# A change to a kernel

A Trainium2 kernel in raw Bass. Each change is traced through the code before it is run; then its result is given, and at the end why.

## The inputs

From the reference program:

~~~python
D_MODEL = 1024
BATCH = 1
SEQ = 256
DEPTH = 1
CHUNK = 64
N_META = 16
BLOCK = math.gcd(N_META, CHUNK)
N_MIXERS = 2
N_LAYERS_A = (DEPTH + N_MIXERS - 1) // N_MIXERS
N_LAYERS_B = DEPTH // N_MIXERS
EPS = 1e-6
D_FF = 2816
A_HEADS = 8
A_DK = D_MODEL // 2 // A_HEADS
A_DV = D_MODEL // A_HEADS
A_CONV = 4
A_QK = A_HEADS * A_DK
A_V = A_HEADS * A_DV
A_COLS = 2 * A_QK + 2 * A_V + 2 * A_HEADS
B_HEADS = 8
B_DK = 128
B_DV = D_MODEL // B_HEADS
B_F = B_HEADS * B_DK
B_I = B_HEADS * B_DV
B_COLS = 2 * B_F + 2 * B_I
DEPTH_2 = 2
N_A_LAYERS = DEPTH_2 // 2
N_B_LAYERS = DEPTH_2 - N_A_LAYERS
NEG_INF = -1e30
GDN_QK_HEADS = 8
GDN_V_HEADS = 16
GDN_HEAD_DIM = 128
GDN_QK_DIM = GDN_QK_HEADS * GDN_HEAD_DIM
GDN_V_DIM = GDN_V_HEADS * GDN_HEAD_DIM
GDN_CONV_DIM = 2 * GDN_QK_DIM + GDN_V_DIM
GDN_IN_DIM = GDN_CONV_DIM + GDN_V_DIM + 2 * GDN_V_HEADS
GDN_CONV_WIDTH = 4
GDN_CHUNK = 64
SWA_Q_HEADS = 16
SWA_KV_HEADS = 4
SWA_GROUP = SWA_Q_HEADS // SWA_KV_HEADS
SWA_WINDOW = 128
def setup_inputs(seed=0):
    out = dict(first_inputs(seed))
    for name, value in second_inputs(seed + 1).items():
        if name != "x":
            out[name + "_2"] = value
    return out
def setup_inputs(seed=0):
    import zlib
    import numpy as np
    out = dict(_drawn_inputs(seed))
    spreads = {}
    factors = {'a_conv_b': 3.451,
     'a_norm_w_2': 4.205,
     'a_out_norm_w_2': 6.774,
     'kv_norm_w_2': 8.0,
     'b_norm_w_2': 8.0,
     'b_sinks_2': 197.091,
     'ffn_norm_w_2': 4.184,
     'ffn_conv_b_2': 4.063,
     'final_norm_w_2': 22.533,
     'rel_bias_table_2': 3.201}
    for name, (base, spread) in spreads.items():
        noise = np.random.default_rng([zlib.crc32(name.encode()), seed]).standard_normal(out[name].shape)
        drawn = base * np.exp(spread * noise) if base else spread * noise
        out[name] = jnp.asarray(drawn.astype(out[name].dtype))
    for name, factor in factors.items():
        out[name] = (out[name] * factor).astype(out[name].dtype)
    return out
~~~

## The kernel

This version passes the check below. Parts that the changes do not touch are left out, as marked.

~~~python
from contextlib import ExitStack
import concourse.bass as bass
import numpy as np
from concourse import mybir
F32 = mybir.dt.float32
F32R = mybir.dt.float32r
ALU = mybir.AluOpType
ACT = mybir.ActivationFunctionType
AX = mybir.AxisListType
P = 128
D = 1024
DC = D // P
SEQ = 256
META = 16
TM = SEQ + META
FF = 2816
FC = FF // P
EPS = 1e-6
# ... lines 19 to 21 left out
GDN_V = 16
# ... lines 23 to 27 left out
SLOTS = 4
TILES = 8
MEMSETS = 6
VEC = {}
# ... lines 32 to 36 left out
    VEC[_name] = _at
    _at += _n
VECS = _at
C_ID, C_NEVER, C_HALF = 0, P, 2 * P
# ... lines 41 to 56 left out
class Steps:
    def __init__(self, sem, names):
        self.sem, self.names, self.at = sem, list(names), 0
    def prime(self, eng):
        eng.sem_inc(self.sem, len(self.names))
    def done(self, instruction, name):
        assert self.names[self.at % len(self.names)] == name, (self.names[self.at % len(self.names)], name)
        self.at += 1
        instruction.then_inc(self.sem, 1)
    def past(self, name):
        return self.sem, len(self.names) + self.names.index(name) + 1
    def wait(self, eng, it, name, back=0):
        n = len(self.names)
        eng.wait_ge(self.sem, (it + (1 - back)) * n + self.names.index(name) + 1)
class Stage:
    def __init__(self, name, weights, iters, units, banks, T, rhs, off=0, look=None, wide=None):
        self.name, self.weights, self.iters, self.units = name, weights, iters, units
        self.banks, self.T, self.rhs, self.off = banks, T, rhs, off
        self.look = look if look is not None else len(banks)
        self.groups = 1 + max(g for u in units for g, _ in u)
        self.first_k = {g: min(k for u in units for q, k in u if q == g) for g in range(self.groups)}
        self.last_k = {g: max(k for u in units for q, k in u if q == g) for g in range(self.groups)}
        self.unit_of = {g: max(n for n, u in enumerate(units) if any(q == g for q, _ in u)) for g in range(self.groups)}
# ... lines 80 to 86 left out
def whole(groups, ks=DC):
# ... lines 88 to 96 left out
def program(nc, a):
    with ExitStack() as ctx:
        def sem(name):
            return ctx.enter_context(nc.semaphore(name))
# ... lines 101 to 119 left out
        H = sb("H", [P, DC, TM])
        xreg_size = 2 * DC * TM * 4
        xreg = region(xreg_size)
        raw = [sb(f"raw{i}", [P, TILES, P]) for i in range(SLOTS)]
        WH = [sb(f"wh{i}", [P, TILES, P], F32R) for i in range(SLOTS)]
        WL = [sb(f"wl{i}", [P, TILES, P], F32R) for i in range(SLOTS)]
        vec = sb("vec", [P, VECS])
# ... lines 127 to 129 left out
        R = row("R")
        RC = row("RC", (P, 4))
        ACC = row("ACC")
        TP = [row(f"tp{i}", (P, 3 + TM)) for i in range(2)]
        scratch = sb("scratch", [P, 2])
# ... lines 135 to 143 left out
        SQB, CV, SG, PR, SC = (buf[i:i + 2] for i in range(0, 10, 2))
# ... lines 145 to 148 left out
        gains = {n: vec[:, VEC[n]:VEC[n] + DC] for n in ("g0", "g1", "g2", "g3", "g4", "g5", "ga", "gkv", "gb", "gf0",
                                                        "gf1", "gfin")}
        def v(name, i):
            return vec[:, VEC[name] + i:VEC[name] + i + 1] if isinstance(i, int) else vec[:, bass.ds(VEC[name] + i, 1)]
        ident = cst[:, C_ID:C_ID + P]
        eps = scratch[:, 0:1]
        bank = [ctx.enter_context(nc.psum_tensor(f"bank{i}", [P, 512], F32)) for i in range(8)]
        AH, AL = carve(big, big_size, AH=([P, FC, TM], F32R), AL=([P, FC, TM], F32R))
        YG, SQ = carve(ext, ext_size, YG=([P, DC, TM], F32), SQ=([P, DC, TM], F32))
# ... lines 158 to 162 left out
        X, A = (XH, XL), (AH, AL)
# ... lines 164 to 171 left out
        up1 = stage("up1", a["w_up1"], 11, up_units, [0, 1, 2, 3], TM, X, wide=[4, 5, 6, 7])
# ... lines 173 to 209 left out
        down4 = stage("down4", a["w_down4"], 4, down_units, [2, 3], SEQ, A)
        for st in stages:
            st.pool_lo = {3} if st in (up3, up4) else set()
        for s, t in zip(stages, stages[1:]):
            s.next = t
        stages[-1].next = None
        s_raw = [sem(f"s_raw{i}") for i in range(SLOTS)]
        s_hi = [sem(f"s_hi{i}") for i in range(SLOTS)]
# ... lines 218 to 225 stand in the diff
        s_h = sem("s_h")
        s_xh, s_xl = sem("s_xh"), sem("s_xl")
        s_sq, s_ss = sem("s_sq"), sem("s_ss")
# ... lines 229 to 235 stand in the diff
        def unit_done(eng, st, it, u):
            eng.wait_ge(s_pe[u % SLOTS], turn(st, it, u) + 2)
        def group_done(eng, st, it, g):
            unit_done(eng, st, it, len(st.units) - 1 if st.opening(it) else st.unit_of[g])
        def group(st, it, g):
            return st.g0 + it * st.groups + g
        def evacuated(eng, st, it, g):
            eng.wait_ge(s_ev, group(st, it, g) + 5)
        def warm(eng, func):
            eng.activation(scratch[:, 1:2], scratch[:, 0:1], func)
        def load_opening(eng, st, u):
            s = u % SLOTS
            eng.wait_ge(s_lo[s], turn(st, 0, u) + 1)
            eng.dma_start(raw[s][:, :, :].rearrange("p (g k) m -> p g k m", g=4),
                          st.weights[0].rearrange("p (g k) m -> p g k m", g=4)[:, :, 2 * u:2 * u + 2, :]
                          ).then_inc(s_raw[s], 16)
        def load_pairs(eng, st, u):
            s = u % SLOTS
            eng.wait_ge(s_lo[s], turn(st, 0, u) + 1)
            eng.dma_start(raw[s][:, :, :].rearrange("p (g k) m -> p g (k m)", g=2),
                          st.weights[u % 2].rearrange("p (g k) m -> p g (k m)", g=2)[:, :, 4 * (u // 2) * P:
                                                                                     4 * (u // 2 + 1) * P]
                          ).then_inc(s_raw[s], 16)
        def run_dma(eng):
            for st in stages:
# ... lines 261 to 268 left out
                if st is mqk:
                    for n in range(2 * SLOTS):
                        eng.wait_ge(s_lo[n % SLOTS], turn(st, n // SLOTS, n % SLOTS) + 1)
                        eng.dma_start(raw[n % SLOTS][:, :, :], st.weights[n % 2, :, n // 2 * DC:n // 2 * DC + DC, :]
                                      ).then_inc(s_raw[n % SLOTS], 16)
# ... lines 274 to 279 left out
                with eng.Fori(int(st.wide is not None), st.iters) as it:
                    for u, tiles in enumerate(st.units):
                        s, n = u % SLOTS, len(tiles)
                        eng.wait_ge(s_lo[s], turn(st, it, u) + 1)
                        eng.dma_start(raw[s][:, 0:n, :], st.weights[bass.ds(it, 1), :, st.at[u]:st.at[u] + n, :]
                                      .rearrange("i p n m -> p (i n) m")).then_inc(s_raw[s], 16)
        def split_hi(eng, st, it, u):
            s, n = u % SLOTS, len(st.units[u])
            k = turn(st, it, u)
            eng.wait_ge(s_raw[s], (k + 1) * 16)
            eng.wait_ge(s_pe[s], k + 1)
            eng.activation(WH[s][:, 0:n, :], raw[s][:, 0:n, :], ACT.Copy).then_inc(s_hi[s], 1)
        def split_lo(eng, st, it, u):
            s, n = u % SLOTS, len(st.units[u])
            eng.wait_ge(s_hi[s], turn(st, it, u) + 1)
            eng.tensor_tensor(WL[s][:, 0:n, :], raw[s][:, 0:n, :], WH[s][:, 0:n, :].bitcast(F32),
                              ALU.subtract).then_inc(s_lo[s], 1)
# ... lines 297 to 307 left out
        def walk(eng, kind, st, c, hooks):
            U = len(st.units)
            todo = order(c, kind)
            lags = [item[0] for item in todo if item != "split"]
            def opening():
# ... lines 313 to 316 left out
                for u in range(U):
                    for item in todo:
                        if item != "split" and u >= item[0]:
                            item[1](eng, 0, u - item[0])
            def body(it, last, first):
                for u in range(U):
                    n = u + SLOTS
                    if first and kind in ("dve", "pool") and u in hooks:
# ... lines 325 to 330 stand in the diff
                                split(eng, kind, st, it + 1, n - U)
                            elif st.next is not None:
# ... lines 333 to 338 stand in the diff
                            item[1](eng, it - 1, u - item[0] + U)
            start = 0
            if st.wide is not None:
                opening()
                start = 1
            elif st.iters > 1 and (hooks or max(lags) > 0):
                body(0, False, True)
                start = 1
            if st.iters - 1 > start:
                with eng.Fori(start, st.iters - 1) as it:
                    body(it, False, False)
            body(st.iters - 1, True, st.iters == 1)
            for u in range(U, U + max(lags)):
                for item in todo:
                    if item != "split" and u - item[0] < U:
                        item[1](eng, st.iters - 1, u - item[0])
# ... lines 355 to 365 stand in the diff
                        eng.matmul(out, WL[u][:, 2 * g + j, :], xh, start=False, stop=False)
                    eng.wait_ge(s_xl, n.x0 + k + 1)
                    for g in range(G):
                        mm = eng.matmul(bank[st.wide[g]][:, 0:T], WH[u][:, 2 * g + j, :], xl, start=False,
                                        stop=k == DC - 1)
                mm.then_inc(s_pe[u], 1)
        def psum(st, it, g):
            c0 = g % 2 * SEQ if st in (gout0, mout0, so0) else 0
            return bank[st.bank_of(it, g)][:, c0:c0 + st.T]
        def multiply_unit(eng, st, it, u, rhs_wait=None, ahead=False):
            (hi, lo), t0, T, s = st.rhs, st.off, st.T, u % SLOTS
            eng.wait_ge(s_lo[s], turn(st, it, u) + 2)
# ... lines 378 to 389 left out
        def keep_warm(eng, n):
            for _ in range(n):
                eng.matmul(bank[7][:, 0:P], mean[:, :], ones[:, :], start=True, stop=True)
        def multiply(eng, st, hooks=None, rhs_wait=None):
# ... lines 394 to 398 left out
            if st.wide is not None:
# ... lines 400 to 404 left out
                eng.wait_ge(s_cst, 16)
# ... lines 406 to 425 left out
        class Root(Norm):
# ... lines 427 to 430 left out
            def stat(self, eng):
                for i, t in enumerate(self.at):
                    mm = eng.matmul(self.col[:, i:i + 1], ACC[:, t:t + P], mean[:, 0:1], start=True, stop=True)
                mm.then_inc(s_st, 1)
            def root(self, eng):
                eng.wait_ge(s_st, self.i)
                eng.activation(RC[:, 0:len(self.at)], self.col, ACT.Sqrt, bias=eps, scale=1.0).then_inc(s_rt, 1)
            def inverse(self, eng):
                eng.wait_ge(s_rt, self.i)
                eng.reciprocal(RC[:, 0:len(self.at)], RC[:, 0:len(self.at)]).then_inc(s_rc, 1)
# ... lines 441 to 447 stand in the diff
        def norm_before(gain, T, h_from):
            o = Root(3, T)
            o.gain, o.T, o.off, o.h = gain, T, TM - T, h_from
            o.x0, n_x[0] = n_x[0], n_x[0] + DC
            o.sq, n_sq[0] = n_sq[0], n_sq[0] + DC
            o.ss, n_ss[0] = n_ss[0], n_ss[0] + DC - 1
            o.r, n_r[0] = n_r[0], n_r[0] + 1
            def high(eng, c):
                o.h(eng, c)
                eng.activation(XH[:, c, 0:T], H[:, c, o.off:TM], ACT.Identity, bias=0.0,
                               scale=gains[gain][:, c:c + 1]).then_inc(s_xh, 1)
            def square(eng, c):
                o.h(eng, c)
                eng.activation(SQ[:, c, 0:T], H[:, c, o.off:TM], ACT.Square).then_inc(s_sq, 1)
            def act(eng):
                for c in range(DC):
                    high(eng, c)
                    square(eng, c)
            def low(eng, c):
                o.h(eng, c)
                eng.wait_ge(s_xh, o.x0 + c + 1)
                eng.scalar_tensor_tensor(XL[:, c, 0:T], H[:, c, o.off:TM], gains[gain][:, c:c + 1],
                                         XH[:, c, 0:T].bitcast(F32), ALU.mult, ALU.subtract).then_inc(s_xl, 1)
            def add(eng, c):
                if c == 0:
                    return
                eng.wait_ge(s_sq, o.sq + c + 1)
                if c > 1:
                    eng.wait_ge(s_ss, o.ss + c - 1)
                eng.tensor_tensor(ACC[:, 0:T], (SQ[:, 0, 0:T] if c == 1 else ACC[:, 0:T]), SQ[:, c, 0:T],
                                  ALU.add).then_inc(s_ss, 1)
            def pe(eng):
                eng.wait_ge(s_ss, o.ss + DC - 1)
                o.stat(eng)
            def copy(eng):
                o.spread_done(eng)
                eng.activation(R[:, 0:T], bank[3][:, 0:T], ACT.Copy).then_inc(s_r, 1)
            def rstd(eng):
                o.root(eng)
                copy(eng)
            o.copy = copy
            o.high, o.square, o.act, o.low, o.add, o.pe, o.rstd = high, square, act, low, add, pe, rstd
            o.ready = lambda eng: eng.wait_ge(s_r, o.r + 1)
            return o
        def norm_streamed(st, which=0):
# ... lines 493 to 495 left out
            def pe(eng):
                st.dv.wait(eng, st.iters - 1, st.acc_last)
                o.stat(eng)
            def rstd(eng):
                o.root(eng)
                o.spread_done(eng)
                eng.activation(R[:, 0:T], bank[4][:, 0:T], ACT.Copy).then_inc(s_r, 1)
            o.pe, o.rstd = pe, rstd
            o.rhs = lambda eng, i=which: lambda k: st.dv.wait(eng, k // G, f"low{i}_{k % G}")
            o.ready = lambda eng: eng.wait_ge(s_r, o.r + 1)
            return o
        def norm_after(st, T):
# ... lines 508 to 511 left out
            def pe(eng):
                st.dv.wait(eng, st.iters - 1, st.acc_last)
                o.stat(eng)
            def dve(eng, follow):
                o.inverse(eng)
                o.spread_done(eng)
                for c in range(DC + 2):
                    if c < DC:
                        eng.tensor_tensor(YG[:, c, 0:T], YG[:, c, 0:T], bank[3][:, 0:T], ALU.mult).then_inc(s_tmp, 1)
                        eng.wait_ge(s_tmp, o.t0 + c + 1)
                        eng.tensor_tensor(H[:, c, off:TM], H[:, c, off:TM], YG[:, c, 0:T], ALU.add).then_inc(s_h, 1)
# ... lines 523 to 527 left out
            o.chunk = lambda eng, c: eng.wait_ge(s_h, o.h0 + c + 1)
            return o
        primed = []
        def steps(kind, name, names):
            s = Steps(sem(f"{kind}_{name}"), names)
            primed.append((kind, s))
            return s
        def leave(st, it, g, ins):
            ins.then_inc(s_ev, 1)
        class UpSteps:
# ... lines 538 to 547 left out
            def scale(self, eng, it, u):
# ... lines 549 to 566 left out
            def high(self, eng, it, u):
                b, T = u // 2, self.st.T
                if u % 2:
                    self.prods.wait(eng, it, f"prod{b}")
                    self.highs.done(eng.activation(AH[:, bass.ds(it * 2 + b, 1), 0:T], PR[b][:, 0:T].unsqueeze(1),
                                                   ACT.Copy), f"high{b}")
            def low(self, eng, it, u):
                b, T, j = u // 2, self.st.T, it * 2 + u // 2
                if u % 2:
                    self.highs.wait(eng, it, f"high{b}")
                    self.lows.done(eng.tensor_tensor(AL[:, bass.ds(j, 1), 0:T], PR[b][:, 0:T].unsqueeze(1),
                                                     AH[:, bass.ds(j, 1), 0:T].bitcast(F32), ALU.subtract), f"low{b}")
            def rhs_wait(self, eng):
                def wait(k):
                    if k == 0:
                        self.lows.wait(eng, self.st.iters - 3, "low1")
                    elif k >= FC - 4:
                        self.lows.wait(eng, k // 2, f"low{k % 2}")
                return wait
        class ConvUpSteps(UpSteps):
# ... lines 587 to 599 left out
            def scale(self, eng, it, u):
# ... lines 601 to 603 left out
                self.taps.wait(eng, it, f"tap0_{(u - 2) % 4}", back=int(u < 2))
# ... lines 605 to 609 left out
            def tap2(self, eng, it, u):
                m, T = it * 4 + u, self.st.T
                evacuated(eng, self.st, it, u)
                if u % 2 == 0:
                    self.silus.wait(eng, it, f"silu{u // 2}", back=1)
                self.tap2s.done(eng.activation(self.dst(u), TP[u % 2][:, 3:3 + T], ACT.Identity,
                                               bias=v(self.bias, m), scale=v(self.w, m + 88)), f"tap2_{u}")
# ... lines 617 to 636 left out
        class NormedSteps:
# ... lines 638 to 644 left out
            def before(self, eng):
                eng.memset(ACC[:, :], 0.0).then_inc(s_ms, 1)
                n_ms[0] += 1
                eng.wait_ge(s_ms, n_ms[0])
            def dve(self, eng, it, u):
                st, T = self.st, self.st.T
                for g in range(self.G):
                    if st.unit_of[g] == u:
                        m = it * self.G + g + self.m0
                        self.ac.wait(eng, it, f"sq{g | 1 if st is mout0 else g}")
# ... lines 655 to 657 left out
                        self.dv.wait(eng, it, f"acc{(g - 1) % self.G}", back=int(g == 0))
                        self.dv.done(eng.tensor_tensor(ACC[:, 0:T], ACC[:, 0:T], SQB[g % 2][:, 0:T], ALU.add),
                                     f"acc{g}")
            def act(self, eng, it, u):
                st, T = self.st, self.st.T
                for g in range(self.G):
                    if st.unit_of[g] == u:
                        group_done(eng, st, it, g)
                        self.dv.wait(eng, it, f"acc{(g - 2) % self.G}", back=int(g < 2))
                        self.ac.done(eng.activation(SQB[g % 2][:, 0:T], psum(st, it, g), ACT.Square),
                                     f"sq{g}")
            def pool(self, eng, it, u):
                pass
        class AddSteps:
            def __init__(self, st, norms, m0=0):
                self.st, self.norms, self.m0 = st, norms, m0
                G = self.G = st.groups
                n = range(len(norms))
                self.dv = steps("dve", st.name, [x for g in range(G) for x in ([f"low{i}_{g}" for i in n]
                                                                               + [f"acc{g}"])])
                self.ac = steps("act", st.name, [x for g in range(G) for x in ([f"high{i}_{g}" for i in n]
                                                                               + [f"sq{g}"])])
                st.dv, st.acc_last = self.dv, f"acc{G - 1}"
            def before(self, eng):
                eng.memset(ACC[:, :], 0.0).then_inc(s_ms, 1)
# ... lines 683 to 704 stand in the diff
                    if st.unit_of[g] != u:
                        continue
                    m = it * self.G + g + self.m0
                    h = H[:, bass.ds(m, 1), META:TM]
                    self.dv.wait(eng, it, f"acc{(g - 2) % self.G}", back=int(g < 2))
                    evacuated(eng, st, it, g)
                    for i, (gain, hi, lo) in enumerate(self.norms):
                        self.ac.done(eng.activation(hi[:, bass.ds(m, 1), 0:T], h, ACT.Identity, bias=0.0,
                                                    scale=v(gain, m)), f"high{i}_{g}")
                    self.ac.done(eng.activation(SQB[g % 2][:, 0:T].unsqueeze(1), h, ACT.Square), f"sq{g}")
            def pool(self, eng, it, u):
                pass
        class ConvSteps:
# ... lines 718 to 725 left out
            def scale(self, eng, it, u):
# ... lines 727 to 729 left out
                self.taps.wait(eng, it, f"tap0_{(u - 2) % 4}", back=int(u < 2))
# ... lines 731 to 733 left out
            def tap3(self, eng, it, u):
                m, T = it * 4 + u + self.m0, self.st.T
                evacuated(eng, self.st, it, u)
                self.silus.wait(eng, it, f"silu{u}", back=1)
                self.tap3s.done(eng.activation(CONV[u][:, 0:T], TP[u % 2][:, 3:3 + T], ACT.Identity,
                                               bias=v(self.bias, m) if self.bias else 0.0,
                                               scale=v(self.w, m + 3 * self.M)), f"tap3_{u}")
            def tap(self, eng, it, u):
                m, T, dst = it * 4 + u + self.m0, self.st.T, CONV[u][:, 0:self.st.T]
                self.tap3s.wait(eng, it, f"tap3_{u}")
                for t in (2, 1, 0):
                    self.taps.done(eng.scalar_tensor_tensor(dst, TP[u % 2][:, t:t + T], v(self.w, m + t * self.M), dst,
                                                            ALU.mult, ALU.add), f"tap{t}_{u}")
                    if t:
                        self.taps.wait(eng, it, f"tap{t}_{u}")
# ... lines 749 to 753 left out
        class ScaleSteps:
# ... lines 755 to 759 left out
            def scale(self, eng, it, u):
# ... lines 761 to 778 left out
        class MGateSteps:
            def __init__(self, st, norm):
# ... lines 781 to 783 left out
                self.ms, self.mb = sem("dma_mgate_out"), sem("dma_mgate_in")
# ... lines 785 to 799 left out
            def dve_rest(self, eng):
                d, ac = self.dv, self.ac
                ac.wait(eng, 0, "ln")
# ... lines 803 to 813 left out
            def act(self, eng):
                d, ac = self.dv, self.ac
                d.wait(eng, 0, "bf")
                ac.done(eng.activation(G1[:, :], GF[:, :], ACT.Abs), "abs")
                ac.wait(eng, 0, "abs")
                ac.done(eng.activation(G2[:, :], G1[:, :], ACT.Exp, scale=-1.0), "exp")
                ac.wait(eng, 0, "exp")
                ac.done(eng.activation(G2[:, :], G2[:, :], ACT.Ln, bias=1.0), "ln")
            def act_rest(self, eng):
                self.dv.wait(eng, 0, "nm")
                self.ac.done(eng.activation(G1[:, :], G1[:, :], ACT.Exp, scale=-1.0), "enm")
            def pool(self, eng):
                self.dv.wait(eng, 0, "negM")
# ... lines 827 to 831 left out
                eng.dma_start(ACM[:, :], mx_d[1, :, 0:META]).then_inc(self.mb, 16)
                eng.dma_start(NMB[:, :, :], mx_d[0, :, META:TM].partition_broadcast(P)).then_inc(self.mb, 16)
# ... lines 834 to 845 left out
        class MCore:
# ... lines 847 to 887 left out
            def act(self, eng):
# ... lines 889 to 945 left out
                def yt(h):
                    eng.wait_ge(*V.past(f"dc{h}"))
                    for n in two:
                        ins = eng.activation(DB[:, h, n * P:(n + 1) * P], bank[HB[h]][:, n * E1:n * E1 + P], ACT.Identity,
                                             bias=0.0, scale=DD[:, h, n:n + 1])
# ... lines 951 to 1052 left out
            def dve(self, eng):
# ... lines 1054 to 1072 left out
                        V.done(eng.scalar_tensor_tensor(dst[:, s:TM], self.out(j)[:, 0:TM - s], v("acw", m + t * 8),
                                                        dst[:, s:TM], ALU.mult, ALU.add), f"tap{j}_{t}")
# ... lines 1075 to 1080 left out
                def bias():
# ... lines 1082 to 1088 left out
                def wa(j):
# ... lines 1090 to 1092 left out
                    for i in two:
                        ins = eng.scalar_tensor_tensor(DA[i][r, :], bank[5][r, 0:SEQ], cst[r, C_HALF + i:C_HALF + i + 1],
# ... lines 1095 to 1238 left out
            def pe(self, eng):
                A, V, T, G = self.A, self.V, self.T, self.G
                def quarter(n):
# ... lines 1242 to 1254 left out
                    for i in (2 * q, 2 * q + 1):
# ... lines 1256 to 1260 left out
                        first, last = k == st.first_k[g], k == st.last_k[g]
                        if st is mout0:
                            first, last = first and g % 2 == 0, last and g % 2 == 1
# ... lines 1264 to 1305 left out
                def s(h):
                    j, h0 = h // 2, 64 * (h % 2)
# ... lines 1308 to 1389 left out
        class GGateSteps:
# ... lines 1391 to 1408 left out
            def dve_rest(self, eng, it=0):
                d, ac = self.dv, self.ac
# ... lines 1411 to 1422 left out
            def act(self, eng, it=0):
                d, ac = self.dv, self.ac
                ac.done(eng.activation(dE[:, 0:1], vec[0:GDN_V, VEC["dn"]:VEC["dn"] + 1], ACT.Exp), "ea")
                d.wait(eng, it, "b")
                ac.done(eng.activation(dB[:, :], dB[:, :], ACT.Exp, scale=-1.0), "eb")
                d.wait(eng, it, "x")
                ac.done(eng.activation(d1[:, :], dA[:, :], ACT.Abs), "abs")
                ac.wait(eng, it, "abs")
                ac.done(eng.activation(d2[:, :], d1[:, :], ACT.Exp, scale=-1.0), "exp")
                ac.wait(eng, it, "exp")
                ac.done(eng.activation(d2[:, :], d2[:, :], ACT.Ln, bias=1.0), "ln")
# ... lines 1434 to 1459 left out
        U, = carve(ext + 32768, 16384, gU=([P, GDN_V, 2, P], F32))
# ... lines 1461 to 1479 left out
        class GCore:
# ... lines 1481 to 1545 left out
            def act(self, eng):
# ... lines 1547 to 1567 left out
                def sq(g):
# ... lines 1569 to 1580 left out
                def ln(g):
                    b = (2, 4)[g % 2]
                    for i in (0, 1):
                        eng.wait_ge(*T.past(f"ss{g}_{i}"))
                        A.done(eng.activation(RT[:, 4 * g + 2 * i:4 * g + 2 * i + 2, :], quad(bank[b + i][:, :], 2), ACT.Ln,
                                              bias=eps), f"ln{g}_{i}")
# ... lines 1587 to 1832 left out
            def dve(self, eng):
# ... lines 1834 to 1876 left out
                def masked(g, x, dst, name):
                    b = (2, 4)[g % 2]
                    for n in two:
                        gram = bank[b + n][:, :].rearrange("p (i x c) -> p i x c", i=2, x=2)[:, :, x, :]
                        ins = eng.tensor_tensor(
# ... lines 1882 to 1935 left out
                def kd(g):
                    eng.wait_ge(*T.past(f"p1k_{g}"))
                    for i in two:
                        h = slice(4 * g + 2 * i, 4 * g + 2 * i + 2)
                        ins = eng.tensor_tensor(KD[g][:, 2 * i:2 * i + 2, :],
# ... lines 1941 to 1947 left out
                def e4(g):
# ... lines 1949 to 1953 left out
                    for h in four:
                        ins = eng.scalar_tensor_tensor(r[:, h, :], bank[HOP[g][1]][:, h * P:(h + 1) * P],
# ... lines 1956 to 1965 left out
                def yo(g):
                    eng.wait_ge(*T.past(f"sp{g}"))
                    eng.wait_ge(*V.past(f"yz{g}"))
                    for i in two:
                        o = dVT[:, 4 * g + 2 * i:4 * g + 2 * i + 2, :]
                        ins = eng.scalar_tensor_tensor(o, o, v("onw", 0), quad(bank[HOP[g][i]][:, :], 2), ALU.mult, ALU.mult)
# ... lines 1972 to 2141 left out
            def pool(self, eng):
# ... lines 2143 to 2147 left out
                def em(g):
# ... lines 2149 to 2152 left out
                    for n in two:
                        ins = eng.tensor_tensor(EA[g % 2][:, n, :, :], GCB[:, 4 * g:4 * g + 4, n * P:(n + 1) * P],
# ... lines 2155 to 2239 left out
            def pe(self, eng):
                A, V, T, G = self.A, self.V, self.T, self.G
                def quarter(h):
# ... lines 2243 to 2254 left out
                    for i in (2 * q, 2 * q + 1):
# ... lines 2256 to 2260 left out
                        first, last = k == st.first_k[g], k == st.last_k[g]
                        if st is gout0:
                            first, last = first and g % 2 == 0, last and g % 2 == 1
# ... lines 2264 to 2499 left out
        class KVSteps:
# ... lines 2501 to 2503 left out
            def dve(self, eng, it, u):
# ... lines 2505 to 2509 left out
                if u < 2:
                    for g in two:
                        for half in two:
                            ins = eng.tensor_tensor(sKD[64 * half:64 * half + 64, 2 * u + g, :],
# ... lines 2514 to 2517 left out
            def act(self, eng, it, u):
                pass
# ... lines 2520 to 2536 left out
        class SCore:
# ... lines 2538 to 2774 left out
            def pe(self, eng):
                A, V, T, G = self.A, self.V, self.T, self.G
                def quarter(n):
# ... lines 2778 to 2780 left out
                    if q == 0:
                        eng.wait_ge(s_lo[s], turn(st, it, u) + 2)
# ... lines 2783 to 2792 left out
                    for i in (2 * q, 2 * q + 1):
                        g, k = st.units[u][i]
                        if j == 0:
                            down3.dv.wait(eng, k // 2, f"low1_{k % 2}")
                        xh, xl = hi[:, k, 0:SEQ], lo[:, k, 0:SEQ]
                        out = psum(so0, 0, g) if st is so0 else bank[j % 2][:, 0:SEQ]
                        first, last = k == st.first_k[g], k == st.last_k[g]
                        if st is so0:
                            first, last = first and g % 2 == 0, last and g % 2 == 1
# ... lines 2802 to 2896 left out
                o(5)
                pt(14)
                d(38, 39)
                pt(15)
                d(39, 40)
                o(6)
# ... lines 2903 to 2909 stand in the diff
        c_down1 = NormedSteps(down1, "g1", 0.5)
        a1 = norm_after(down1, TM)
        n2 = norm_before("g2", TM, a1.chunk)
        mv.norm = n2
        c_mg = MGateSteps(mgate, n2)
        c_mv = ScaleSteps(mv, n2, lambda m: VT[:, bass.ds(m, 1), :])
        core1 = MCore(c_mg, n2)
        c_mout0 = NormedSteps(mout0, "g3", 1.0)
        c_mout1 = NormedSteps(mout1, "g3", 1.0, 4)
# ... lines 2919 to 2932 left out
        def rhs7(eng):
            def wait(k):
                if k < 4:
                    c_gout0.dv.wait(eng, 0, f"low0_{k}")
                else:
                    c_gout1.dv.wait(eng, (k - 4) // 2, f"low0_{k % 2}")
# ... lines 2939 to 2947 left out
        def rhs9(eng):
            def wait(k):
                if k < 4:
                    c_so0.dv.wait(eng, 0, f"low0_{k}")
                else:
                    c_so1.dv.wait(eng, 0, f"low0_{k - 4}")
# ... lines 2954 to 2956 left out
        n10 = norm_streamed(down4)
        def prime(eng, kind):
            for k, s in primed:
                if k == kind:
                    s.prime(eng)
        def walk_all(eng, kind):
# ... lines 2963 to 2966 left out
            def normed(st, c, after, before):
                if kind == "dve":
                    c.before(eng)
                if kind == "act":
                    warm(eng, ACT.Sqrt)
                go(st, c)
                if kind == "act":
                    after.root(eng)
# ... lines 2975 to 2987 stand in the diff
                if kind == "dve":
                    n1.add(eng, c)
            go(up1, c_up1, act={"act": n1.rstd}, dve={"dve": n1.inverse})
            normed(down1, c_down1, a1, n2)
            if kind == "pool":
                pool_onehot(eng)
            for u in range(SLOTS):
                split(eng, kind, mv, 1, u)
            if kind == "act":
                n2.rstd(eng)
            if kind == "dve":
                n2.inverse(eng)
                for u in range(SLOTS):
                    c_mv.scale(eng, 0, u)
            core(core1)
            if kind == "dve":
                c_mout0.before(eng)
# ... lines 3005 to 3013 stand in the diff
                n4.act(eng)
            if kind == "dve":
                a3.dve(eng, n4)
            if kind == "dve":
                eng.wait_ge(s_bias, 16)
            go(up2, c_up2, act={"act": n4.rstd}, dve={"dve": n4.inverse})
# ... lines 3020 to 3035 left out
            if kind == "dve":
# ... lines 3037 to 3041 left out
                for u in range(SLOTS):
                    c_gz0.scale(eng, 0, u)
            core(core2)
            if kind == "dve":
                c_gout0.before(eng)
                c_gout0.dve(eng, 0, 6)
# ... lines 3048 to 3057 stand in the diff
            go(skv, c_kv, act={0: n8.rstd}, dve={0: n8.inverse})
            core(core3)
            if kind == "dve":
                c_so0.before(eng)
# ... lines 3062 to 3123 stand in the diff
            prime(eng, "pe")
            for s in range(SLOTS):
                eng.sem_inc(s_pe[s], 1)
            eng.wait_ge(s_ms, MEMSETS)
            multiply(eng, up1)
            multiply(eng, down1, None, c_up1.rhs_wait(eng))
            keep_warm(eng, 5)
# ... lines 3131 to 3137 stand in the diff
            for u in range(SLOTS):
                multiply_unit(eng, mout1, 0, u, ahead=u < 2)
            keep_warm(eng, 5)
# ... lines 3141 to 3154 stand in the diff
            for u in (1, 2, 3):
                multiply_unit(eng, ggate, 0, u, ahead=True)
            n6.spread(eng)
            multiply_unit(eng, gz1, 0, 0, ahead=True)
            multiply_unit(eng, gz1, 0, 1, ahead=True)
            evacuated(eng, ggate, 0, 0)
            multiply_unit(eng, gz1, 0, 2, ahead=True)
            n6.ready(eng)
# ... lines 3163 to 3167 left out
            multiply(eng, up3, {1: n7.pe, 2: n7.spread}, rhs7(eng))
            multiply(eng, down3, None, c_up3.rhs_wait(eng))
            multiply(eng, skv, {1: n8.pe, 2: n8.spread}, n8.rhs(eng))
            core3.pe(eng)
            for u in range(SLOTS):
                multiply_unit(eng, so1, 0, u, ahead=True)
            multiply(eng, up4, {1: n9.pe, 2: n9.spread}, rhs9(eng))
            multiply(eng, down4, None, c_up4.rhs_wait(eng))
            n10.pe(eng)
            n10.spread(eng)
def _tiles(w):
    k, m = w.shape
    return w.reshape(k // P, P, m // P, P).transpose(2, 1, 0, 3)
def _bodies(tiles, groups):
    m, p, k, f = tiles.shape
    return np.ascontiguousarray(tiles.reshape(m // groups, groups, p, k, f).transpose(0, 2, 1, 3, 4)
                                .reshape(m // groups, p, groups * k, f))
def _pairs(w):
    t = _tiles(w)
    return _bodies(t.reshape(2, FC, *t.shape[1:]).transpose(1, 0, 2, 3, 4).reshape(t.shape), 4)
# ... lines 3188 to 3203 left out
def kernel(**inputs):
# ... lines 3205 to 3214 left out
    vecs = {"acw": _col(i["a_conv_w"][0]), "acb": _col(i["a_conv_b"][0]), "dcw": _col(gdn_cw),
# ... lines 3216 to 3228 left out
    h0 = np.concatenate([i["meta_tokens"], i["x"][0]], axis=0).T.reshape(DC, P, TM).transpose(1, 0, 2)
# ... lines 3230 to 3253 left out
~~~

## The check

Each version is built for the chip and then run in the instruction-level simulator with its race detector on. The run must end, and the outputs must be finite and agree with the reference within bounds. A version can fail by a data race, a semaphore race, a deadlock, NaN or inf, wrong values, a read of memory that it has not written, or a refusal by the build. The simulator fills memory that was never written with NaN and refuses most reads of bytes that still belong to an earlier tile.

## Change 1, to the kernel above

~~~diff
--- before.py
+++ after.py
@@ -218,8 +218,9 @@
         s_lo = [sem(f"s_lo{i}") for i in range(SLOTS)]
         s_pe = [sem(f"s_pe{i}") for i in range(SLOTS)]
         s_ev = sem("s_ev")
-        s_in, s_cst = sem("s_in"), sem("s_cst")
-        s_h0 = [sem(f"s_h0_{i}") for i in range(DC // 2)]
+        s_in, s_in2, s_cst = sem("s_in"), sem("s_in2"), sem("s_cst")
+        s_first, s_first_hi, s_first_lo = sem("s_first"), sem("s_first_hi"), sem("s_first_lo")
+        s_h0 = [sem(f"s_h0_{i}") for i in range(1 + DC // 2)]
         s_ms = sem("s_ms")
         s_rel, s_bias = sem("s_rel"), sem("s_bias")
         s_bias_pe, s_bias_dve = sem("s_bias_pe"), sem("s_bias_dve")
@@ -229,7 +230,7 @@
         s_st = sem("s_st")
         s_rt, s_rc, s_sp, s_r = sem("s_rt"), sem("s_rc"), sem("s_sp"), sem("s_r")
         s_tmp = sem("s_tmp")
-        s_fin, s_out = sem("s_fin"), sem("s_out")
+        s_fin, s_fin2, s_tail, s_out = sem("s_fin"), sem("s_fin2"), sem("s_tail"), sem("s_out")
         LO_POOL = {3}
         def turn(st, it, u):
             return it * (len(st.units) // SLOTS) + (st.u0 + u) // SLOTS
@@ -325,6 +326,8 @@
                         hooks[u](eng)
                     for item in todo:
                         if item == "split":
+                            if last and u == U - 1 and kind == "act" and isinstance(c, NormedSteps):
+                                c.act(eng, it, u)
                             if n < U:
                                 split(eng, kind, st, it, n)
                             elif not last:
@@ -333,6 +336,8 @@
                                 split(eng, kind, st.next, 0, n - U)
                             if first and kind == "act" and u in hooks:
                                 hooks[u](eng)
+                        elif last and u == U - 1 and kind == "act" and isinstance(c, NormedSteps):
+                            pass
                         elif u >= item[0]:
                             item[1](eng, it, u - item[0])
                         elif not first:
@@ -355,11 +360,16 @@
         def multiply_opening(eng, st, n):
             (hi, lo), T, G = st.rhs, st.T, st.groups
             for u in range(SLOTS):
-                eng.wait_ge(s_lo[u], turn(st, 0, u) + 2)
+                if st is up1 and u == 0:
+                    eng.wait_ge(s_first_lo, 1)
+                else:
+                    eng.wait_ge(s_lo[u], turn(st, 0, u) + 2)
                 for j in (0, 1):
                     k = 2 * u + j
                     xh, xl = hi[:, k, 0:T], lo[:, k, 0:T]
                     eng.wait_ge(s_xh, n.x0 + k + 1)
+                    if st is up1 and k == 1:
+                        eng.wait_ge(s_lo[u], turn(st, 0, u) + 2)
                     for g in range(G):
                         out = bank[st.wide[g]][:, 0:T]
                         eng.matmul(out, WH[u][:, 2 * g + j, :], xh, start=k == 0, stop=False)
@@ -441,7 +451,7 @@
             def spread(self, eng):
                 eng.wait_ge(s_rc, self.i)
                 for i, t in enumerate(self.at):
-                    mm = eng.matmul(self.b[:, t:t + P], RC[:, i:i + 1].to_broadcast([P, P]), ident, start=True, stop=True)
+                    mm = eng.transpose(self.b[:, t:t + P], RC[:, i:i + 1].to_broadcast([P, P]), ident)
                 mm.then_inc(s_sp, 1)
             def spread_done(self, eng):
                 eng.wait_ge(s_sp, self.i)
@@ -683,22 +693,29 @@
                 n_ms[0] += 1
                 eng.wait_ge(s_ms, n_ms[0])
             def dve(self, eng, it, u):
-                st, T = self.st, self.st.T
-                for g in range(self.G):
-                    if st.unit_of[g] != u:
-                        continue
-                    m = it * self.G + g + self.m0
-                    h = H[:, bass.ds(m, 1), META:TM]
-                    group_done(eng, st, it, g)
-                    leave(st, it, g, eng.tensor_tensor(h, psum(st, it, g).unsqueeze(1), h, ALU.add))
-                    for i, (gain, hi, lo) in enumerate(self.norms):
-                        self.ac.wait(eng, it, f"high{i}_{g}")
-                        self.dv.done(eng.scalar_tensor_tensor(lo[:, bass.ds(m, 1), 0:T], h, v(gain, m),
-                                                              hi[:, bass.ds(m, 1), 0:T].bitcast(F32), ALU.mult,
-                                                              ALU.subtract), f"low{i}_{g}")
-                    self.ac.wait(eng, it, f"sq{g}")
-                    self.dv.wait(eng, it, f"acc{(g - 1) % self.G}", back=int(g == 0))
-                    self.dv.done(eng.tensor_tensor(ACC[:, 0:T], ACC[:, 0:T], SQB[g % 2][:, 0:T], ALU.add), f"acc{g}")
+                groups = [g for g in range(self.G) if self.st.unit_of[g] == u]
+                for n, g in enumerate(groups):
+                    if n == 0:
+                        self.add(eng, it, g)
+                    if n + 1 < len(groups):
+                        self.add(eng, it, groups[n + 1])
+                    self.rest(eng, it, g)
+            def place(self, it, g):
+                return H[:, bass.ds(it * self.G + g + self.m0, 1), META:TM]
+            def add(self, eng, it, g):
+                st, h = self.st, self.place(it, g)
+                group_done(eng, st, it, g)
+                leave(st, it, g, eng.tensor_tensor(h, psum(st, it, g).unsqueeze(1), h, ALU.add))
+            def rest(self, eng, it, g):
+                m, T, h = it * self.G + g + self.m0, self.st.T, self.place(it, g)
+                for i, (gain, hi, lo) in enumerate(self.norms):
+                    self.ac.wait(eng, it, f"high{i}_{g}")
+                    self.dv.done(eng.scalar_tensor_tensor(lo[:, bass.ds(m, 1), 0:T], h, v(gain, m),
+                                                          hi[:, bass.ds(m, 1), 0:T].bitcast(F32), ALU.mult,
+                                                          ALU.subtract), f"low{i}_{g}")
+                self.ac.wait(eng, it, f"sq{g}")
+                self.dv.wait(eng, it, f"acc{(g - 1) % self.G}", back=int(g == 0))
+                self.dv.done(eng.tensor_tensor(ACC[:, 0:T], ACC[:, 0:T], SQB[g % 2][:, 0:T], ALU.add), f"acc{g}")
             def act(self, eng, it, u):
                 st, T = self.st, self.st.T
                 for g in range(self.G):
@@ -2903,7 +2920,7 @@
                 o(7)
                 d(40, 48)
         def loaded(eng, c=None):
-            eng.wait_ge(s_h0[c // 2], 16)
+            eng.wait_ge(s_h0[DC // 2 if c == 0 else c // 2], 16)
         n1 = norm_before("g0", TM, loaded)
         up1.norm = n1
         c_up1 = UpSteps(up1, n1)
@@ -2975,13 +2992,31 @@
                     before.act(eng)
                 if kind == "dve":
                     after.dve(eng, before)
-            for u in range(SLOTS):
+            if kind == "act":
+                n1.high(eng, 0)
+                eng.wait_ge(s_first, 16)
+                eng.activation(WH[0][:, 0:TILES:2, :], raw[0][:, 0:TILES:2, :], ACT.Copy).then_inc(s_first_hi, 1)
+                n1.high(eng, 1)
+                eng.wait_ge(s_raw[0], 16)
+                eng.activation(WH[0][:, 1:TILES:2, :], raw[0][:, 1:TILES:2, :], ACT.Copy).then_inc(s_hi[0], 1)
+            if kind == "dve":
+                n1.low(eng, 0)
+                eng.wait_ge(s_first_hi, 1)
+                eng.tensor_tensor(WL[0][:, 0:TILES:2, :], raw[0][:, 0:TILES:2, :], WH[0][:, 0:TILES:2, :].bitcast(F32),
+                                  ALU.subtract).then_inc(s_first_lo, 1)
+                n1.low(eng, 1)
+                eng.wait_ge(s_hi[0], 1)
+                eng.tensor_tensor(WL[0][:, 1:TILES:2, :], raw[0][:, 1:TILES:2, :], WH[0][:, 1:TILES:2, :].bitcast(F32),
+                                  ALU.subtract).then_inc(s_lo[0], 1)
+            for u in range(1, SLOTS):
                 for c in (2 * u, 2 * u + 1):
                     if kind == "act":
                         n1.high(eng, c)
                     if kind == "dve":
                         n1.low(eng, c)
                 split(eng, kind, stages[0], 0, u)
+            if kind in ("act", "dve"):
+                eng.wait_ge(s_in2, 16)
             for c in range(DC):
                 if kind == "act":
                     n1.square(eng, c)
@@ -3005,9 +3040,9 @@
                 c_mout0.dve(eng, 0, 3)
                 c_mout0.dv.wait(eng, 0, "acc3")
             if kind == "act":
-                warm(eng, ACT.Sqrt)
                 c_mout0.act(eng, 0, 3)
                 c_mout0.dv.wait(eng, 0, "acc3")
+                warm(eng, ACT.Sqrt)
             go(mout1, c_mout1)
             if kind == "act":
                 a3.root(eng)
@@ -3048,10 +3083,10 @@
                 c_gout0.dve(eng, 0, 7)
                 c_gout0.dv.wait(eng, 0, "acc3")
             if kind == "act":
-                warm(eng, ACT.Sqrt)
                 c_gout0.act(eng, 0, 6)
                 c_gout0.act(eng, 0, 7)
                 c_gout0.dv.wait(eng, 0, "acc3")
+                warm(eng, ACT.Sqrt)
             go(gout1, c_gout1)
             go(up3, c_up3, act={0: n7.rstd}, dve={0: n7.inverse}, pool={u: c_kv.load_bias(u) for u in range(SLOTS)})
             added(down3, c_down3)
@@ -3062,62 +3097,79 @@
                 c_so0.dve(eng, 0, 3)
                 c_so0.dv.wait(eng, 0, "acc3")
             if kind == "act":
-                warm(eng, ACT.Sqrt)
                 c_so0.act(eng, 0, 3)
                 c_so0.dv.wait(eng, 0, "acc3")
+                warm(eng, ACT.Sqrt)
             go(so1, c_so1)
             go(up4, c_up4, act={0: n9.rstd}, dve={0: n9.inverse})
             added(down4, c_down4)
             if kind == "act":
-                n10.root(eng)
+                for c in (DC - 2, DC - 1):
+                    evacuated(eng, down4, down4.iters - 1, 1)
+                    eng.activation(YG[:, c, 0:SEQ], H[:, c, META:TM], ACT.Identity, bias=0.0,
+                                   scale=gains["gfin"][:, c:c + 1]).then_inc(s_tail, 1)
+                n10.rstd(eng)
             if kind == "dve":
                 n10.inverse(eng)
                 n10.spread_done(eng)
-                for c in range(DC):
+                for c in range(DC - 2):
                     eng.scalar_tensor_tensor(H[:, c, META:TM], H[:, c, META:TM], gains["gfin"][:, c:c + 1],
                                              bank[4][:, 0:SEQ], ALU.mult, ALU.mult).then_inc(s_fin, 1)
+            if kind == "pool":
+                n10.ready(eng)
+                for c in (DC - 2, DC - 1):
+                    eng.wait_ge(s_tail, c + 3 - DC)
+                    eng.tensor_tensor(YG[:, c, 0:SEQ], YG[:, c, 0:SEQ], R[:, 0:SEQ], ALU.mult).then_inc(s_fin2, 1)
         block = ctx.enter_context(nc.Block())
         @block.sync
         def _(eng):
-            for u in range(SLOTS):
+            eng.dma_start(H[:, 0:1, :], a["h0"][:, 0:1, :]).then_inc(s_h0[DC // 2], 16)
+            w0 = up1.weights[0].rearrange("p (g k) m -> p g k m", g=4)
+            eng.dma_start(raw[0][:, 0:TILES:2, :], w0[:, :, 0, :]).then_inc(s_first, 16)
+            eng.dma_start(H[:, 1:2, :], a["h0"][:, 1:2, :]).then_inc(s_h0[0], 16)
+            eng.dma_start(raw[0][:, 1:TILES:2, :], w0[:, :, 1, :]).then_inc(s_raw[0], 16)
+            for u in range(1, SLOTS):
                 eng.dma_start(H[:, 2 * u:2 * u + 2, :], a["h0"][:, 2 * u:2 * u + 2, :]).then_inc(s_h0[u], 16)
                 load_opening(eng, up1, u)
             run_dma(eng)
-            for c in range(0, DC, 2):
+            for c in range(0, DC - 2, 2):
                 eng.wait_ge(s_fin, c + 2)
                 eng.dma_start(a["out"][:, c:c + 2, :], H[:, c:c + 2, META:TM]).then_inc(s_out, 16)
+            eng.wait_ge(s_fin2, 2)
+            eng.dma_start(a["out"][:, DC - 2:DC, :], YG[:, DC - 2:DC, 0:SEQ]).then_inc(s_out, 16)
             eng.wait_ge(s_out, 16 * DC // 2)
         @block.gpsimd
         def _(eng):
+            for s in LO_POOL:
+                eng.sem_inc(s_lo[s], 1)
             prime(eng, "pool")
             eng.wait_ge(s_h0[DC // 2 - 1], 16)
+            eng.dma_start(vec[:, VEC["acw"]:VECS], a["vecs"][:, VEC["acw"]:VECS]).then_inc(s_in2, 16)
             eng.dma_start(cst[:, :], a["consts"]).then_inc(s_cst, 16)
             eng.dma_start(rel[0:BUCKETS, :], a["rel_table"]).then_inc(s_rel, 16)
-            for s in LO_POOL:
-                eng.sem_inc(s_lo[s], 1)
+            eng.wait_ge(s_in2, 16)
             walk_all(eng, "pool")
         @block.scalar
         def _(eng):
             n = VEC["acw"]
             eng.dma_start(vec[:, 0:n], a["vecs"][:, 0:n]).then_inc(s_in, 16)
-            eng.dma_start(vec[:, n:VECS], a["vecs"][:, n:VECS]).then_inc(s_in, 16)
             prime(eng, "act")
-            eng.wait_ge(s_in, 32)
+            eng.wait_ge(s_in, 16)
             eng.wait_ge(s_ms, MEMSETS)
             walk_all(eng, "act")
         @block.vector
         def _(eng):
-            prime(eng, "dve")
-            eng.memset(scratch[:, :], EPS).then_inc(s_ms, 1)
             for s in set(range(SLOTS)) - LO_POOL:
                 eng.sem_inc(s_lo[s], 1)
+            eng.memset(scratch[:, :], EPS).then_inc(s_ms, 1)
+            prime(eng, "dve")
             eng.sem_inc(s_ev, 4)
             eng.memset(ones[:, :], 1.0).then_inc(s_ms, 1)
             eng.memset(mean[:, :], 1.0 / D).then_inc(s_ms, 1)
             for t in TP:
                 eng.memset(t[:, 0:3], 0.0).then_inc(s_ms, 1)
             eng.memset(rel[BUCKETS:BUCKETS + 1, :], NEG).then_inc(s_ms, 1)
-            eng.wait_ge(s_in, 32)
+            eng.wait_ge(s_in, 16)
             walk_all(eng, "dve")
         @block.tensor
         def _(eng):
@@ -3131,7 +3183,7 @@
             a1.pe(eng)
             keep_warm(eng, 1)
             a1.spread(eng)
-            keep_warm(eng, 6)
+            keep_warm(eng, 3)
             multiply(eng, mv)
             multiply(eng, mgate)
             core1.pe(eng)
@@ -3141,14 +3193,14 @@
             a3.pe(eng)
             keep_warm(eng, 1)
             a3.spread(eng)
-            keep_warm(eng, 6)
+            keep_warm(eng, 3)
             multiply(eng, up2)
             multiply(eng, down2, None, c_up2.rhs_wait(eng))
             keep_warm(eng, 5)
             a5.pe(eng)
             keep_warm(eng, 1)
             a5.spread(eng)
-            keep_warm(eng, 6)
+            keep_warm(eng, 3)
             multiply_opening(eng, gz0, n6)
             multiply_unit(eng, ggate, 0, 0, ahead=True)
             n6.pe(eng)
~~~

### Trace

1. The diff, in order.
 - Semaphores: `s_in2`, `s_first`, `s_first_hi`, `s_first_lo`, a fifth `s_h0`, `s_fin2`, `s_tail`.
 - `walk`: in a last body at `u == U - 1`, ACT runs `c.act` of `NormedSteps` before the split.
 - `multiply_opening`: up1 slot 0 waits in two halves.
 - `spread`: `matmul` becomes `transpose`.
 - `AddSteps.dve`: `add` of the next group precedes `rest` of this one.
 - `loaded`: chunk 0 has its own semaphore.
 - Opening of `walk_all`: slot 0 split in halves; `s_in2` wait before the squares.
 - `warm` moved after the `act` calls at three places.
 - Tail: ACT and Pool finish chunks 6 and 7 through `YG` and `R`; DVE finishes 0 to 5.
 - Queue preambles: loads divided, `s_in` target 16, pool priming earlier.
 - `keep_warm` 6 becomes 3.

2. Slot 0 layout. `load_opening` filled `raw[0]` viewed as (g=4, k=2), so tile 2g+j holds k=j. The new DMAs write tiles 0,2,4,6 from `w0[:, :, 0, :]` and 1,3,5,7 from `w0[:, :, 1, :]`, shape [128,4,128] on both sides. PE at k=0 reads `WH[0][:, 2 * g + 0]`, the even tiles. The halves agree.

3. Can PE read an unsplit half? Even `WL` tiles raise `s_first_lo`, after DVE waited on `s_first_hi`, after ACT waited on `s_first` 16. PE waits `s_first_lo` 1. At k=1 it waits `s_lo[0]` at `turn + 2` = 2, which is prime 1 plus the odd subtract. `s_raw[0]` is 16, and the next turn asks for 32. The reload of `raw[0]` waits `s_lo[0]` 2, reached by the later of two subtracts on DVE's FIFO. The omitted `s_pe[0] >= 1` wait guarded no earlier reader. This place closes.

4. Opening chunks. `loaded(0)` waits `s_h0[4]`, `loaded(1)` waits `s_h0[0]`, and chunks 2 to 7 wait `s_h0[1..3]`. All five are filled once by sync. ACT issues `high` 0,1,2,...,7 and DVE `low` in the same order, so `s_xh` and `s_xl` still count to 8. Pool enters at u=1 and had nothing visible for slot 0.

5. `vec`. The first DMA writes columns below `VEC["acw"]` and raises `s_in`; the second now raises `s_in2` from the gpsimd queue. ACT and DVE read only the `g0` gains before `wait_ge(s_in2, 16)`. The order in `VEC` is left out; a nonempty first part holding gains is consistent with the printed split. Pool waits `s_in2` itself. The gpsimd DMA waits `s_h0[3]`, which sync issues before `load_opening(3)`, so there is no cycle.

6. `walk`. Can `c.act` early block the chain? For down1 at the last iteration it waits for PE to finish unit U-1, whose weights were split at u = U-5. Its `acc` waits for g<2 use `back=1`, the preceding iteration. PE needs nothing from next-stage unit 3. For mout1, with one iteration, a wait on `acc{g-2}` concerns earlier groups; the unit table is left out. The lag of the act item is also left out; with lag 0 each act runs exactly once. No printed line shows a cycle.

7. `spread`. Old: out[i,j] = sum over k of RC[k]·ident[k,j] = RC[j]. The transpose of a column-broadcast gives in[j,i] = RC[j], the same. Everything is fp32 into an fp32 bank, and the Trainium skill's PSUM page says transposes write the input dtype uncast. If the blocks at `self.at` overlap, both write equal values. This closes.

8. `AddSteps`. With groups 0 and 1 ending in one unit, the order is add 0, add 1, rest 0, rest 1. `s_ev` rises in group order, and the `low` and `acc` names keep their order. `rest` reads H only after `high` or `sq`, which waited for `evacuated`. ACT's square waits on `acc{g-2}`, not on a later add. Each add has its own `group_done`. This closes.

9. Tail counts. The last down4 iteration has m = 3·2+g, that is 6 and 7. ACT waits `evacuated(..., 1)`, which covers both. `YG` 6 and 7 are written with `s_tail` 1 and 2; Pool waits `c + 3 - DC` = 1 and 2. Pool's operands `YG` and `R` are SBUF, as it needs. `s_fin` reaches 6; sync asks 2, 4, 6. `s_fin2` reaches 2. `s_out` gets 3+1 DMAs = 64, matching `16 * DC // 2` = 64.

10. Tail PSUM. ACT formerly did only `n10.root`. It now does `n10.rstd`, whose lines are `o.root(eng)`, `o.spread_done(eng)`, `eng.activation(R[:, 0:T], bank[4][:, 0:T], ACT.Copy).then_inc(s_r, 1)`. DVE does `n10.inverse`, `n10.spread_done`, then six `scalar_tensor_tensor` with input `bank[4][:, 0:SEQ]`. Does anything order the ACT read and the DVE reads? Both wait on the same `s_sp` value. DVE has no wait on `s_r`; only Pool has `n10.ready`. ACT has no wait on `s_fin`. So both engines are released by the same PE increment and read all 128 partitions of bank 4 together, 256 columns each.

11. Is read against read a fault? The Trainium skill's PSUM page says any two different engines on one bank and quadrant collide, ScalarE read with VectorE read included, same bytes or not. The kernel heeds that elsewhere: `NormedSteps.dve` waits `sq{g | 1}` for mout0, so that DVE does not read one half of a shared bank while ACT squares the other. Earlier streamed norms printed here have ACT copy `bank[4]` to `R`, with DVE only running `inverse`. The tail is the new place where both read, and no line closes it.

12. Remaining places. `warm` writes only `scratch[:, 1:2]` and moves within ACT. `keep_warm` touches bank 7 with a smaller count. The six memsets still meet `MEMSETS`. `s_lo[3]` is primed earlier, which is harmless.

13. Weighing. The counts and the opening hold. The standing fault is the unordered pair on bank 4 after the final spread, released together on every schedule. The forecast is a bank conflict reported as a data race; the remaining doubt is whether two reads are flagged.

Verdict before the run: it fails with a data race (chance of passing: 27 in 100).

### Result

The version failed with a data race.

~~~text
PsumBankConflict: PSUM bank conflict (core 0): Activation READ(bank4) and the earlier DVE READ(bank4) both use PSUM bank 4, partitions 0-31, and nothing orders them: the earlier instruction is DVE instruction #1664 and engine Activation is only synchronized with DVE instructions through #1658.
Prior Instruction I-6643 : DVE TensorScalarPtr out=[dt.float32@H_49_set+1376:[[2176, 128], [1, 256]]] in=[dt.float32@H_49_set+1376:[[2176, 128], [1, 256]], dt.float32@vec_62_set+93:[[637, 128], [1, 1]], dt.float32@bank4_set:[[512, 128], [1, 256]]] op0=AluOpType.mult reverse0=False op1=AluOpType.mult reverse1=False apply_transpose=False is_tensor_scalar_addr=False is_scalar_tensor_tensor=True is_tensor_tensor_scan=False negate_second_output=False  update:S[s_fin]++1
Current Instruction I-3721 : ACT Activation wait:S[s_sp]>=11 out=[dt.float32@R_66_set:[[272, 128], [1, 256]]] in=[dt.float32@bank4_set:[[512, 128], [1, 256]], 0, 1, 0] func=ActivationFunctionType.Copy  update:S[s_r]++1
~~~

## Trying a fix

Step 10 found it. `Activation READ(bank4)`, released by `s_sp>=11`, is the copy into `R`; DVE #1664 is the chunk 5 product (1376 = 5·272 + 16). ACT knows DVE only through #1658. DVE must read after `s_r`, which `n10.ready` supplies.

~~~diff
--- before.py
+++ after.py
@@ -3113,4 +3113,5 @@
                 n10.inverse(eng)
                 n10.spread_done(eng)
+                n10.ready(eng)
                 for c in range(DC - 2):
                     eng.scalar_tensor_tensor(H[:, c, META:TM], H[:, c, META:TM], gains["gfin"][:, c:c + 1],
~~~

`s_r` rises when the ACT copy out of bank 4 completes, so all six DVE reads follow it. No cycle arises: the copy needs the PE spread, the spread needs `s_rc`, and DVE raises that in `n10.inverse` before the new wait. No count changes and Pool already uses the same wait. The printed earlier norms have no such pair. What remains is a second fault that the first hid, in the `YG` tail or in left-out lines. Chance of passing: 87 in 100.

The patched version passed the check.

The pass confirms that the wait for `s_r` closes the conflict and shows no second fault; a chip did not run the patched version. It cures the fault: the six DVE reads of bank 4 come after ACT's copy, and the kept `n10.spread_done` is implied by that wait. It gives up DVE's freedom to start before the copy ends, and no part of the change. No other printed place needs mending, and no run tested the other hunks one by one.

## Why change 1 failed

The deciding rule is in the Trainium skill's PSUM page: two different engines may not access one bank and quadrant at once, reads against reads included. Before the change ACT issued only `n10.root` here, so DVE was the sole reader of bank 4 after the final spread.

A chip would be harmed when the reads overlap: the same page measures ScalarE-read with VectorE-read as raising `PSUM_COLLISION` and mostly returning wrong data. This kernel on a chip is not run.

The trace in hindsight. The forecast was right. Step 10 decided it by finding both engines released by one `s_sp` value with no `s_r` or `s_fin` wait between them, and step 11 supplied the read-against-read rule. The result settles step 13's doubt "whether two reads are flagged": they are. The vector column order in step 5, and the unit table and item lag in step 6, rested on left-out lines. The patched version keeps those hunks and passed the check, so the simulator found no fault in them.

To carry over. When a change gives a second engine an access to a PSUM bank, list every access by another engine to the same bank and the same 32-partition quadrants, and find a wait that orders each pair, even if both only read. Two engines released by the same semaphore value are not ordered by it.
